# A change to a kernel

A Trainium2 kernel in raw Bass. Each change is traced through the code before it is run; then its result is given, and at the end why.

## The inputs

From the reference program:

~~~python
D_MODEL = 1024
BATCH = 1
SEQ = 1024
DEPTH = 1
HEAD_DIM = 64
N_HEADS_SB = 4
N_HEADS_DIL = 4
N_HEADS_FOX = 4
W_SB = N_HEADS_SB * HEAD_DIM
W_DIL = N_HEADS_DIL * HEAD_DIM
W_FOX = N_HEADS_FOX * HEAD_DIM
CONV_WIDTH = D_MODEL - W_SB - W_DIL - W_FOX
N_CONV_GROUPS = 4
CONV_K = 3
DIL_PATTERNS = ((128, 1), (512, 4), (2048, 16))
BLOCK_Q = 128
REL_BUCKETS = 32
REL_MAX_DIST = 2048
D_FF = ((8 * D_MODEL + 3 * 256 - 1) // (3 * 256)) * 256
PROJ_WIDTH = 3 * W_SB + 3 * W_DIL + 3 * W_FOX + 3 * CONV_WIDTH + N_HEADS_FOX
DN_ALPHA = (2 * DEPTH) ** 0.25
DN_BETA = (8 * DEPTH) ** -0.25
LN_EPS = 1e-5
kernel_name = "hybrid_parallel_sb_dilated_fox_shortconv"
_drawn_inputs = setup_inputs
def setup_inputs(seed: int = 0) -> dict:
    key = jax.random.key(seed)
    ks = jax.random.split(key, 13)
    f32 = jnp.float32
    nrm = lambda k, shape, s: jax.random.normal(k, shape, f32) * s
    return {
        "x": jax.random.normal(ks[0], (BATCH, SEQ, D_MODEL), f32),
        "w_in": nrm(ks[1], (DEPTH, D_MODEL, PROJ_WIDTH), D_MODEL ** -0.5),
        "f_bias": 1.0 + nrm(ks[2], (DEPTH, N_HEADS_FOX), 0.1),
        "conv_w": nrm(ks[3], (DEPTH, CONV_K, CONV_WIDTH), CONV_K ** -0.5),
        "w_out": nrm(ks[4], (DEPTH, D_MODEL, D_MODEL), D_MODEL ** -0.5 * DN_BETA),
        "rel_bias": nrm(ks[5], (REL_BUCKETS, N_HEADS_DIL), 0.1),
        "ln1_g": 1.0 + nrm(ks[6], (DEPTH, D_MODEL), 0.02),
        "ln1_b": nrm(ks[7], (DEPTH, D_MODEL), 0.02),
        "w_gate": nrm(ks[8], (DEPTH, D_MODEL, D_FF), D_MODEL ** -0.5),
        "w_up": nrm(ks[9], (DEPTH, D_MODEL, D_FF), D_MODEL ** -0.5),
        "w_down": nrm(ks[10], (DEPTH, D_FF, D_MODEL), D_FF ** -0.5 * DN_BETA),
        "ln2_g": 1.0 + nrm(ks[11], (DEPTH, D_MODEL), 0.02),
        "ln2_b": nrm(ks[12], (DEPTH, D_MODEL), 0.02),
    }
def setup_inputs(seed=0):
    import zlib
    import numpy as np
    out = dict(_drawn_inputs(seed))
    spreads = {}
    factors = {'f_bias': 53.888, 'rel_bias': 8.0, 'ln1_b': 2.751, 'ln2_g': 8.015, 'ln2_b': 8.174}
    for name, (base, spread) in spreads.items():
        noise = np.random.default_rng([zlib.crc32(name.encode()), seed]).standard_normal(out[name].shape)
        drawn = base * np.exp(spread * noise) if base else spread * noise
        out[name] = __import__('jax').numpy.asarray(drawn.astype(out[name].dtype))
    for name, factor in factors.items():
        out[name] = (out[name] * factor).astype(out[name].dtype)
    return out
~~~

## The kernel

This version passes the check below. Parts that the changes do not touch are left out, as marked.

~~~python
from contextlib import ExitStack
import concourse.bass as bass
import numpy as np
from concourse import mybir
F32 = mybir.dt.float32
F32R = mybir.dt.float32r
BF16 = mybir.dt.bfloat16
ACT = mybir.ActivationFunctionType
ALU = mybir.AluOpType
P = 128
S = 1024
D = 1024
KC = D // P
ST = S // P
HALF = 512
HD = 64
SCALE = HD ** -0.5
FF = 2816
FC = FF // P
GROUPS = FC // 2
PAIRED = (GROUPS - 3) // 2
GATES = 4
W_KIND = 3 * 256
CONV0 = 3 * W_KIND
GATE0 = CONV0 + 3 * 256
ALPHA = 2.0 ** 0.25
EPS = 1e-5
MASKED = 1e30
BUCKETS, MAX_DIST = 32, 2048
SB, DIL, FOX = 0, 1, 2
VW = 192
TAB = 1279
TOEP = 1152
def bucket_starts():
    d = np.arange(S)
    exact = BUCKETS // 2
    nf = np.maximum(d, 1).astype(np.float32)
    large = exact + (np.log(nf / np.float32(exact)) / np.float32(np.log(MAX_DIST / exact))
                     * np.float32(BUCKETS - exact)).astype(np.int32)
    b = np.where(d < exact, d, np.minimum(large, BUCKETS - 1))
    return [(int(k), int(np.argmax(b == k))) for k in range(BUCKETS) if (b == k).any()]
def layer(nc, x, w_in, f_bias, conv_w, w_out, rel_bias, ln1_g, ln1_b, w_gate, w_up, w_down,
          ln2_g, ln2_b, out):
    x, out = x[0], out[0]
    w_in, w_out, w_gate, w_up, w_down = w_in[0], w_out[0], w_gate[0], w_up[0], w_down[0]
    qk_scr = nc.dram_tensor("qk_scr", [6, 2, P, 2, S], F32, kind="Internal").ap()
    v_scr = nc.dram_tensor("v_scr", [6, P, 2, ST, VW], F32, kind="Internal").ap()
    tab_scr = nc.dram_tensor("tab_scr", [4, TAB], F32, kind="Internal").ap()
    cum_scr = nc.dram_tensor("cum_scr", [4, S], F32, kind="Internal").ap()
    X_Q = 2 * ST
    KIND_Q = 12
    PROJ_UNITS = 6 * 3
    CONV_ORDER = [("b", 0), ("c", 0), ("b", 1), ("h", 0), ("c", 1), ("h", 1), ("f", 0)]
    CONV_COL = {"b": CONV0, "c": CONV0 + 256, "h": CONV0 + 512}
    STEPS = [(pr, h, g) for pr in range(6) for h in range(2) for g in (0, 2, 1, 3)]
    NS = len(STEPS)
    CUM = [0]
    for _, _, g in STEPS:
        CUM.append(CUM[-1] + g + 1)
    QUANTA = [(s, j) for s in range(NS) for j in range(STEPS[s][2] + 1)]
    TILES = [(s, a) for s in range(2, NS) for a in range(2)]
    def on_dve(s, a):
        return kind(s) == SB and STEPS[s][2] >= 2 and a == 1
    def finished(s, a, dve):
        return sum(on_dve(r, b) == dve for r in range(s + 1) for b in range(2) if (r, b) <= (s, a))
    def start(s, a):
        return CUM[s - 2] + min(a, STEPS[s - 2][2])
    def kind(s):
        return STEPS[s][0] // 2
    def width(s):
        return (2 * STEPS[s][2] + 2) * P
    persistent, early, attn, late = ExitStack(), ExitStack(), ExitStack(), ExitStack()
    with persistent:
        def sb(stack, name, shape, dt=F32):
            return stack.enter_context(nc.sbuf_tensor(name, shape, dt))
        def sem(name):
            return persistent.enter_context(nc.semaphore(name))
        act_hi = sb(persistent, "act_hi", [P, KC, S], F32R)
        act_lo = sb(persistent, "act_lo", [P, KC, S], F32R)
        ident = sb(persistent, "ident", [P, P])
        ident_bf = sb(persistent, "ident_bf", [P, P], BF16)
        eps_t = sb(persistent, "eps_t", [P, 1])
        to_attn = ExitStack()
        q_st, kh_st, kl_st, v_t = [], [], [], []
        def stacks(stack, par):
            for lst, nm in ((q_st, "q_st"), (kh_st, "kh_st"), (kl_st, "kl_st")):
                lst.append([sb(stack, f"{nm}{par}{h}", [P, S], F32R) for h in range(2)])
            v_t.append(sb(stack, f"v_t{par}", [P, 2, ST, VW], F32R))
        stacks(to_attn, 0)
        conv_out = sb(to_attn, "conv_out", [P, 2, S])
        masks = sb(to_attn, "masks", [P, 2, 2, 256], BF16)
        raw = sb(early, "raw", [P, 3, D])
        w_hi = sb(early, "w_hi", [P, 3, D], F32R)
        w_lo = sb(early, "w_lo", [P, 3, D], F32R)
        stg = sb(early, "stg", [P, 4, 2, HALF], F32R)
        stg_v = sb(early, "stg_v", [P, 2, 2, 2, 2, VW], F32R)
        scratch = sb(early, "scratch", [P, 4, D])
        conv_u = sb(early, "conv_u", [P, S + 2])
        gate_f = sb(early, "gate_f", [GATES, S])
        gate_e = sb(early, "gate_e", [GATES, S])
        conv_wt = sb(early, "conv_wt", [P, 3, 2])
        rel_t = sb(early, "rel_t", [4, BUCKETS])
        fb_t = sb(early, "fb_t", [4, 1])
# ... lines 104 to 107 left out
        rest = [sb(attn, f"rest{n}", [P, 2, S]) for n in range(2)]
        pt_hi = sb(attn, "pt_hi", [P, 3, 2, 256], F32R)
        pt_lo = sb(attn, "pt_lo", [P, 3, 2, 256], F32R)
        bias_t = sb(attn, "bias_t", [P, 2, TOEP])
        negmax = sb(attn, "negmax", [P, 8])
        den = sb(attn, "den", [P, 8])
        rden = sb(attn, "rden", [P, 8])
# ... lines 115 to 130 left out
        psA = persistent.enter_context(nc.psum_tensor("psA", [P, 4, HALF], F32))
        psB = persistent.enter_context(nc.psum_tensor("psB", [P, 4, HALF], F32))
# ... lines 133 to 137 left out
        q_done, q_hi, q_lo = sem("q_done"), sem("q_hi"), sem("q_lo")
        stored_qk = [sem(f"stored_qk{i}") for i in range(4)]
        stored_v = [sem(f"stored_v{i}") for i in range(2)]
        gap_zeroed = sem("gap_zeroed")
        tab_ready, tab_stored = sem("tab_ready"), sem("tab_stored")
        conv_done, conv_act, conv_dve = sem("conv_done"), sem("conv_act"), sem("conv_dve")
        conv_ready = sem("conv_ready")
        gate_step = sem("gate_step")
        cum_ready, cum_stored = sem("cum_ready"), sem("cum_stored")
        qkv_loaded = [sem("qkv_loaded0"), sem("qkv_loaded1")]
        bias_loaded = [sem("bias_loaded0"), sem("bias_loaded1")]
        z_ready, z_read_act, z_read_dve = sem("z_ready"), sem("z_read_act"), sem("z_read_dve")
        exp_done, rden_ready, probs_ready = sem("exp_done"), sem("rden_ready"), sem("probs_ready")
        probs_ready_dve = sem("probs_ready_dve")
        rest_scanned = sem("rest_scanned")
        pt_ready, pt_hi_done, pt_lo_done = sem("pt_ready"), sem("pt_hi_done"), sem("pt_lo_done")
        pv_done, o_hi, o_lo = sem("pv_done"), sem("o_hi"), sem("o_lo")
        conv_split = sem("conv_split")
        raw3_loaded = [sem(f"raw3_loaded{i}") for i in range(3)]
        w3hi_ready, w3lo_ready = sem("w3hi_ready"), sem("w3lo_ready")
# ... lines 158 to 166 left out
        def in_unit(col):
            return w_in[:, col].rearrange("(k p) n -> p k n", p=P)
        def as_chunks(slot):
            return slot.rearrange("p (k n) -> p k n", k=KC)
        block = persistent.enter_context(nc.Block())
        @block.sync
        def _(sp):
# ... lines 174 to 180 left out
            QK_COL = [0, 256, 128, 384]
            def load_qk(col, slot):
                sp.dma_start(as_chunks(raw[:, slot, :]), in_unit(col)).then_inc(raw_loaded[slot], 16)
            def load_v(kind_i, half, slot):
                rows = w_in[half * HALF:(half + 1) * HALF, bass.ds(kind_i * W_KIND + 512, 256)]
                sp.dma_start(raw[:, slot, :].rearrange("p (k n) -> p k n", k=4),
                             rows.rearrange("(k p) n -> p k n", p=P)).then_inc(raw_loaded[slot], 16)
# ... lines 188 to 197 left out
            with sp.Fori(0, 3) as i:
                for c in range(6):
# ... lines 200 to 215 left out
                    elif c == 5:
                        for v in range(4):
                            sp.wait_ge(q_lo, 12 * i + (X_Q + 8 + v + 1))
                            for pr in range(2):
                                sp.dma_start(
                                    v_scr[bass.ds(2 * i + pr, 1), :, :, 2 * v:2 * v + 2, :]
                                    .rearrange("a p t s n -> (a p) t (s n)"),
                                    stg_v[:, v % 2, :, pr, :, :].rearrange("p t s n -> p t (s n)").bitcast(F32))\
                                  .then_inc(stored_v[v % 2], 16)
            for c in range(3, 7):
                u = PROJ_UNITS + c
# ... lines 227 to 242 left out
            def load_pair(pr):
                par = pr % 2
                for h in range(2):
                    for which, part, stride, dst in ((0, 0, S, q_st), (1, 0, 0, kh_st), (1, 1, 0, kl_st)):
                        at = ((pr * 2 + which) * P + h * HD) * 2 * S + part * S
                        sp.dma_start(dst[par][h][:, :].bitcast(F32),
                                     bass.AP(qk_scr.tensor, at, [[stride, 2], [2 * S, HD], [1, S]]))\
                          .then_inc(qkv_loaded[par], 16)
                sp.dma_start(v_t[par][:, :, :, :].bitcast(F32), v_scr[pr]).then_inc(qkv_loaded[par], 16)
            def load_bias(hd):
                if hd < 8:
                    src = bass.AP(tab_scr.tensor, (hd - 4) * TAB, [[1, P], [1, TOEP]])
                    dst = bias_t[:, hd % 2, :]
                else:
                    src = bass.AP(cum_scr.tensor, (hd - 8) * S, [[0, P], [1, S]])
                    dst = bias_t[:, hd % 2, 0:S]
                sp.dma_start(dst, src).then_inc(bias_loaded[hd % 2], 16)
            load_pair(0)
            sp.wait_ge(tab_stored, 16)
            sp.wait_ge(cum_ready, 1)
            sp.dma_start(cum_scr, gate_e[:, :]).then_inc(cum_stored, 16)
            sp.wait_ge(cum_stored, 16)
            sp.wait_ge(conv_ready, 4)
# ... lines 266 to 268 left out
            for pr in range(2, 6):
                sp.wait_ge(pv_done, CUM[8 * (pr - 1)])
                load_pair(pr)
                for hd in (2 * pr, 2 * pr + 1) if pr > 2 else ():
                    sp.wait_ge(z_read_dve, 8 * (hd - 2 - 4) + 8)
                    load_bias(hd)
            sp.wait_ge(pv_done, CUM[8 * 5])
            def slot_free(u):
                if isinstance(u, int) and u < 3:
                    return
                sp.wait_ge(w3hi_ready, u - 2)
                sp.wait_ge(w3lo_ready, u - 2)
# ... lines 281 to 295 left out
            def load_gu(u, slot, w, chunk):
                slot_free(u)
                sp.dma_start(as_chunks(raw3[:, slot, :]),
                             w[:, bass.ds(chunk * P, P)].rearrange("(k p) n -> p k n", p=P))\
                  .then_inc(raw3_loaded[slot], 16)
            def load_dn(u, slot, chunk):
                slot_free(u)
                sp.dma_start(raw3[:, slot, :], w_down[bass.ds(chunk * P, P), :])\
                  .then_inc(raw3_loaded[slot], 16)
# ... lines 305 to 307 left out
            def load_group(it, j):
                at = 12 + 6 * j
                load_gu(12 * it + at, at % 3, w_gate, 4 * it + (2 * j + 2))
                load_gu(12 * it + (at + 1), (at + 1) % 3, w_up, 4 * it + (2 * j + 2))
                load_dn(12 * it + (at + 2), (at + 2) % 3, 4 * it + 2 * j)
                load_dn(12 * it + (at + 3), (at + 3) % 3, 4 * it + (2 * j + 1))
                load_gu(12 * it + (at + 4), (at + 4) % 3, w_gate, 4 * it + (2 * j + 3))
                load_gu(12 * it + (at + 5), (at + 5) % 3, w_up, 4 * it + (2 * j + 3))
# ... lines 316 to 337 left out
        def _(pool):
            pool.memset(ident[:, :], 0.0).then_inc(consts_ready, 1)
            pool.wait_ge(consts_ready, 1)
            pool.affine_select(out=ident[:, :], in_=ident[:, :], compare_op=ALU.not_equal, fill=1.0,
                               base=0, pattern=[[-1, P]], channel_multiplier=1).then_inc(consts_ready, 1)
            pool.memset(stg_v[:, :, :, :, :, HD:P].rearrange("p s t r k n -> p (s t r k) n").bitcast(F32),
                        0.0).then_inc(gap_zeroed, 1)
            pool.memset(conv_u[:, 0:2], 0.0).then_inc(gap_zeroed, 1)
            pool.memset(eps_t[:, :], EPS).then_inc(gap_zeroed, 1)
            pool.wait_ge(consts_ready, 2)
            pool.tensor_copy(ident_bf[:, :], ident[:, :]).then_inc(consts_ready, 1)
            pool.memset(masks[:, :, :, :].rearrange("p a b n -> p (a b n)"), 0.0).then_inc(consts_ready, 1)
            pool.wait_ge(consts_ready, 4)
            for strict in range(2):
                for a in range(2):
# ... lines 353 to 356 left out
            def split_lo(u, slot, n_loaded):
                pool.wait_ge(raw_loaded[slot], n_loaded)
                pool.wait_ge(whi_ready, u + 1)
                pool.tensor_tensor(w_lo[:, slot, :], raw[:, slot, :], w_hi[:, slot, :].bitcast(F32),
                                   ALU.subtract).then_inc(wlo_ready, 1)
            with pool.Fori(0, 3) as i:
                for c in range(6):
# ... lines 364 to 367 left out
            for ch in range(2):
                pool.wait_ge(q_hi, X_Q + 3 * KIND_Q + ch + 1)
                pool.tensor_tensor(act_lo[:, 6 + ch, :], conv_out[:, ch, :],
                                   act_hi[:, 6 + ch, :].bitcast(F32), ALU.subtract).then_inc(conv_split, 1)
            def probabilities(s, a):
                t, W = 2 * s + a, width(s)
                p = probs[s % 3][:, a, 0:W]
                if kind(s) == SB:
                    pool.wait_ge(rest_scanned, t + 1)
                    pool.tensor_tensor(p[:, 0:W - 1], p[:, 0:W - 1], rest[s % 2][:, a, 1:W], ALU.mult)\
                        .then_inc(probs_ready, 1)
                else:
                    pool.wait_ge(rden_ready, t - 32 + 1)
                    pool.tensor_tensor(p, p, rden[:, t % 8:t % 8 + 1].broadcast_to([P, W]), ALU.mult)\
                        .then_inc(probs_ready, 1)
            def split3_lo(u, slot, n_loaded):
                pool.wait_ge(raw3_loaded[slot % 3], n_loaded)
                pool.wait_ge(w3hi_ready, u + 1)
                pool.tensor_tensor(w3_lo[:, slot, :], raw3[:, slot % 3, :], w3_hi[:, slot, :].bitcast(F32),
                                   ALU.subtract).then_inc(w3lo_ready, 1)
            for s in range(NS):
                for a in range(2):
                    if not on_dve(s, a):
                        probabilities(s, a)
            for u in range(12):
                split3_lo(u, u % 6, 16 * (u // 3 + 1))
            with pool.Fori(0, PAIRED) as it:
                for c in range(12):
# ... lines 396 to 399 left out
        def _(act):
            def split_hi(slot, n_loaded):
                act.wait_ge(raw_loaded[slot], n_loaded)
                act.activation(w_hi[:, slot, :], raw[:, slot, :], ACT.Copy).then_inc(whi_ready, 1)
            for Q in range(X_Q):
                st, h = divmod(Q, 2)
# ... lines 406 to 410 left out
                   .then_inc(q_hi, 1)
            for c in (1, 2):
                split_hi(c, 16)
            act.wait_ge(gap_zeroed, 1)
            with act.Fori(0, 3) as i:
                for c in range(6):
                    if c < 4:
                        for n in range(2):
                            Q = 2 * c + n
# ... lines 420 to 424 left out
                    elif c == 5:
                        for v in range(4):
                            act.wait_ge(q_done, 12 * i + (X_Q + 8 + v + 1))
                            if v >= 2:
                                act.wait_ge(stored_v[v % 2], 64 * i + 32)
                            for pr in range(2):
                                op = act.activation(
                                    stg_v[:, v % 2, 0, pr, :, :]
                                    .rearrange("p s (w n) -> p s w n", n=HD)[:, :, 0:3:2, :],
                                    psA[:, v, :].rearrange("p (s r w n) -> p s r w n", s=2, r=2, w=2)
                                    [:, :, pr, :, :], ACT.Copy)
                            op.then_inc(q_hi, 1)
# ... lines 437 to 443 left out
            for c, (what, ch) in enumerate(CONV_ORDER):
                for n in range(2):
# ... lines 446 to 455 left out
                    act.activation(conv_b[:, ch, cols] if what == "b" else conv_c[:, cols], bank,
                                   ACT.Copy).then_inc(conv_act, 1)
                if c + 3 < len(CONV_ORDER):
                    u = PROJ_UNITS + c + 3
# ... lines 460 to 462 left out
            def softmax_part(s, a):
                t, W = 2 * s + a, width(s)
                p = probs[s % 3][:, a, 0:W]
                if kind(s) == SB:
                    z = psA[:, 2 * a:2 * a + 2, :].rearrange("p b n -> p (b n)")[:, 0:W]
                    if s >= 3:
                        act.wait_ge(pt_ready, CUM[s - 2])
                    elif s == 2:
                        act.wait_ge(conv_split, 2)
                    act.wait_ge(z_ready, t + 1)
                    act.activation(p, z, ACT.Sigmoid, scale=-1.0)
                    if s >= 2:
                        if on_dve(s - 2, a):
                            act.wait_ge(probs_ready_dve, finished(s - 2, a, True))
                        else:
                            act.wait_ge(probs_ready, finished(s - 2, a, False))
                    act.activation(rest[s % 2][:, a, 0:W], z, ACT.Sigmoid).then_inc(z_read_act, 1)
                else:
                    act.wait_ge(z_read_dve, t - 32 + 1)
                    act.activation(p, p, ACT.Exp, bias=negmax[:, t % 8:t % 8 + 1], scale=-1.0,
                                   accum_out=den[:, t % 8:t % 8 + 1]).then_inc(exp_done, 1)
            def transposed_hi(s, j):
                k = CUM[s] + j
                act.wait_ge(pt_ready, k + 1)
                if k >= 3:
                    act.wait_ge(pv_done, k - 2)
                act.activation(pt_hi[:, k % 3, :, :].rearrange("p b n -> p (b n)"), psB[:, k % 2, :],
                               ACT.Copy).then_inc(pt_hi_done, 1)
            def mixed_hi(s):
                pr, h, g = STEPS[s]
                act.wait_ge(pv_done, CUM[s + 1])
                lanes = slice(h * HD, (h + 1) * HD)
                act.activation(act_hi[lanes, pr, g * 256:(g + 1) * 256], psB[lanes, 2 + s % 2, 0:256],
                               ACT.Copy).then_inc(o_hi, 1)
            def split3_hi(slot, n_loaded):
                act.wait_ge(raw3_loaded[slot % 3], n_loaded)
                act.activation(w3_hi[:, slot, :], raw3[:, slot % 3, :], ACT.Copy).then_inc(w3hi_ready, 1)
            for s in range(2):
                for a in range(2):
                    softmax_part(s, a)
                if s == 0:
                    for ch in range(2):
                        act.wait_ge(conv_ready, 2 * ch + 2)
                        act.activation(act_hi[:, 6 + ch, :], conv_out[:, ch, :], ACT.Copy)\
                           .then_inc(q_hi, 1)
            act.activation(gate_e[:, :], gate_f[:, :], ACT.Abs).then_inc(gate_step, 1)
            act.wait_ge(gate_step, 3)
            act.activation(gate_e[:, :], gate_e[:, :], ACT.Exp, scale=-1.0).then_inc(gate_step, 1)
            act.wait_ge(gate_step, 4)
            act.activation(gate_e[:, :], gate_e[:, :], ACT.Ln, bias=1.0).then_inc(gate_step, 1)
            for k, (s, j) in enumerate(QUANTA):
                transposed_hi(s, j)
                for r, a in TILES:
                    if start(r, a) + (0 if kind(r) == SB else 1) == k:
                        softmax_part(r, a)
                for r in range(NS):
                    if CUM[r + 1] + 1 == k:
                        mixed_hi(r)
                if CUM[NS - 2] <= k < CUM[NS - 2] + 3:
                    split3_hi(k - CUM[NS - 2], 16)
            mixed_hi(NS - 1)
            def split3(u):
                if u >= 6:
                    act.wait_ge(wo_done, ST if u < 10 else 2 * ST)
                split3_hi(u % 6, 16 * (u // 3 + 1))
            def ln_root(n, st):
                act.wait_ge(ln_stats, n + 1)
                act.activation(std[:, st % 2, 0:1], mv[:, st % 2, 1:2], ACT.Sqrt, bias=eps_t[:, 0:1])\
                   .then_inc(ln_std, 1)
            def x1_hi_part(st):
                for h in range(2):
                    q = 2 * st + h
                    act.wait_ge(x1_t, q + 1)
                    act.activation(act_hi[:, 4 * h:4 * h + 4, st * P:(st + 1) * P],
                                   psB[:, q % 4, :].rearrange("p (k n) -> p k n", k=4), ACT.Copy)\
                       .then_inc(x1_hi, 1)
                act.activation(y[:, st, :], y[:, st, :], ACT.Copy, scale=ALPHA).then_inc(x1_scaled, 1)
            for u in range(3, 10):
                split3(u)
# ... lines 542 to 546 left out
            for u in range(10, 14):
                split3(u)
            def gated_unit(n_gu, par, ch):
                for n in range(2):
                    act.wait_ge(gu_done, n_gu + n + 1)
                    act.activation(silu_t[:, n, :], psA[:, 2 * n, :], ACT.Silu).then_inc(silu_done, 1)
                for n in range(2):
                    act.wait_ge(h_done, n_gu + n + 1)
                    act.activation(h_hi[:, par, ch, n * HALF:(n + 1) * HALF], h_t[:, n, :], ACT.Copy)\
                       .then_inc(hhi_done, 1)
            gated_unit(0, 0, 0)
            gated_unit(2, 0, 1)
            def group(it, j):
                for m in range(3):
                    for c in range(2):
                        u = 12 + 6 * j + 2 * m + 2 + c
                        split3_hi(u % 6, 64 * it + 16 * (u // 3 + 1))
                    if m != 1:
                        gated_unit(8 * it + (4 + 4 * j + m), (j + 1) % 2, m // 2)
# ... lines 566 to 576 left out
        def _(dve):
            chained = [0]
            def chain(op):
                chained[0] += 1
                op.then_inc(dve_step, 1)
                dve.wait_ge(dve_step, chained[0])
            for Q in range(X_Q):
# ... lines 584 to 586 left out
                dve.tensor_tensor(act_lo[part], psA[:, Q % 4, :].rearrange("p (k n) -> p k n", k=4),
                                  act_hi[part].bitcast(F32), ALU.subtract).then_inc(q_lo, 1)
            tab = conv_out[0:4].rearrange("p a n -> p (a n)")[:, 0:TAB]
            base = conv_u[0:4, 2:2 + S]
# ... lines 591 to 602 left out
                chain(dve.tensor_scalar(tab[:, lo + TAB - S:hi + 1 + TAB - S:step], base[:, lo:hi + 1:step],
                                        -float(np.log(count)), None, ALU.add))
            dve.memset(base, 0.0).then_inc(tab_ready, 1)
            dve.wait_ge(gap_zeroed, 1)
            with dve.Fori(0, 3) as i:
                for c in range(4):
                    for n in range(2):
                        Q = 2 * c + n
# ... lines 611 to 619 left out
                for v in range(4):
                    dve.wait_ge(q_hi, 12 * i + (X_Q + 8 + v + 1))
                    for pr in range(2):
                        heads = [stg_v[:, v % 2, part, pr, :, :]
                                 .rearrange("p s (w n) -> p s w n", n=HD)[:, :, 0:3:2, :]
                                 for part in range(2)]
                        op = dve.tensor_tensor(
                            heads[1], psA[:, v, :].rearrange("p (s r w n) -> p s r w n", s=2, r=2, w=2)
                            [:, :, pr, :, :], heads[0].bitcast(F32), ALU.subtract)
                    op.then_inc(q_lo, 1)
            dve.wait_ge(tab_stored, 16)
            dve.wait_ge(gap_zeroed, 3)
            n_act = {("c", 0): 2, ("c", 1): 6}
            for c, (what, ch) in enumerate(CONV_ORDER):
                if what != "h":
# ... lines 635 to 652 left out
            def scores_min(s, a):
# ... lines 654 to 664 left out
                dve.wait_ge(z_ready, t + 1)
                dve.wait_ge(pt_ready, CUM[s - 2])
                if g == 0 and a == 0:
                    dve.wait_ge(bias_loaded[hd % 2], 16 * ((hd - 4) // 2 + 1))
# ... lines 669 to 672 left out
            def shares(s, a):
                t, W = 2 * s + a, width(s)
                if kind(s) == SB:
                    r = rest[s % 2][:, a, 0:W]
                    dve.wait_ge(z_read_act, t + 1)
                    dve.tensor_tensor_scan(r[:, ::-1], r[:, ::-1], r[:, ::-1], 1.0, ALU.mult, ALU.bypass)\
                       .then_inc(rest_scanned, 1)
                    if on_dve(s, a):
                        p = probs[s % 3][:, a, 0:W - 1]
                        dve.wait_ge(rest_scanned, t + 1)
                        dve.tensor_tensor(p, p, r[:, 1:W], ALU.mult).then_inc(probs_ready_dve, 1)
                else:
                    c = slice(t % 8, t % 8 + 1)
                    dve.wait_ge(exp_done, t - 32 + 1)
                    dve.reciprocal(rden[:, c], den[:, c]).then_inc(rden_ready, 1)
            def transposed_lo(s, j):
                k = CUM[s] + j
                dve.wait_ge(pt_hi_done, k + 1)
                dve.tensor_tensor(pt_lo[:, k % 3, :, :].rearrange("p b n -> p (b n)"), psB[:, k % 2, :],
                                  pt_hi[:, k % 3, :, :].rearrange("p b n -> p (b n)").bitcast(F32),
                                  ALU.subtract).then_inc(pt_lo_done, 1)
            def mixed_lo(s):
                pr, h, g = STEPS[s]
                dve.wait_ge(o_hi, s + 1)
                lanes = slice(h * HD, (h + 1) * HD)
                dve.tensor_tensor(act_lo[lanes, pr, g * 256:(g + 1) * 256], psB[lanes, 2 + s % 2, 0:256],
                                  act_hi[lanes, pr, g * 256:(g + 1) * 256].bitcast(F32), ALU.subtract)\
                   .then_inc(o_lo, 1)
            for s in range(2):
                for a in range(2):
                    shares(s, a)
# ... lines 704 to 708 left out
            for k, (s, j) in enumerate(QUANTA):
# ... lines 710 to 715 left out
                        shares(r, a)
                for r in range(NS):
                    if CUM[r + 1] + 1 == k:
                        mixed_lo(r)
            mixed_lo(NS - 1)
            ln_chained = [0]
            def ln_chain(op):
                ln_chained[0] += 1
                op.then_inc(ln_step, 1)
                dve.wait_ge(ln_step, ln_chained[0])
            def ln_moments(st):
                for n in range(2):
                    op = dve.bn_stats(stats[:, st % 2, n, :], y[:, st, n * HALF:(n + 1) * HALF])
                ln_chain(op)
                dve.bn_aggr(mv[:, st % 2, :], stats[:, st % 2, :, :]).then_inc(ln_stats, 1)
            def ln_finish(n, st, parts=1):
                dve.wait_ge(ln_std, n + 1)
                dve.wait_ge(ln_stats, n + 1)
                ln_chain(dve.reciprocal(std[:, st % 2, 1:2], std[:, st % 2, 0:1]))
                yt = y[:, st, :]
                ln_chain(dve.scalar_tensor_tensor(out=yt, in0=yt, scalar=mv[:, st % 2, 0:1],
                                                  in1=gb[:, 0, :], op0=ALU.subtract, op1=ALU.mult))
                for part in range(parts):
                    cols = slice(part * D // parts, (part + 1) * D // parts)
                    dve.scalar_tensor_tensor(out=yt[:, cols], in0=yt[:, cols], scalar=std[:, st % 2, 1:2],
                                             in1=gb[:, 1, cols], op0=ALU.mult, op1=ALU.add)\
                       .then_inc(ln_done, 1)
            def x1_lo_part(st):
                for h in range(2):
                    q = 2 * st + h
                    part = (slice(None), slice(4 * h, 4 * h + 4), slice(st * P, (st + 1) * P))
                    dve.wait_ge(x1_hi, q + 1)
                    dve.tensor_tensor(act_lo[part], psB[:, q % 4, :].rearrange("p (k n) -> p k n", k=4),
                                      act_hi[part].bitcast(F32), ALU.subtract).then_inc(psb_drained, 1)
# ... lines 750 to 768 left out
            def gated_unit(n_gu, par, ch):
                for n in range(2):
                    dve.wait_ge(silu_done, n_gu + n + 1)
                    if not (isinstance(n_gu, int) and n_gu == 0):
                        dve.wait_ge(hlo_done, n_gu + (n - 1))
                    dve.tensor_tensor(h_t[:, n, :], psA[:, 2 * n + 1, :], silu_t[:, n, :], ALU.mult)\
                       .then_inc(h_done, 1)
                for n in range(2):
                    cols = slice(n * HALF, (n + 1) * HALF)
                    dve.wait_ge(hhi_done, n_gu + n + 1)
                    dve.tensor_tensor(h_lo[:, par, ch, cols], h_t[:, n, :],
                                      h_hi[:, par, ch, cols].bitcast(F32), ALU.subtract).then_inc(hlo_done, 1)
            def add_down(n_dn, st, nh):
                q = 2 * st + nh
                dve.wait_ge(dn_done, n_dn + q + 1)
                yp = y[:, st, nh * HALF:(nh + 1) * HALF]
                dve.tensor_tensor(yp, yp, psB[:, q % 4, :], ALU.add).then_inc(psb_drained, 1)
# ... lines 786 to 788 left out
            def group(it, j):
                gated_unit(8 * it + (4 + 4 * j), (j + 1) % 2, 0)
                for q in range(16):
                    add_down(32 * it + 16 * j, q // 2, q % 2)
                gated_unit(8 * it + (4 + 4 * j + 2), (j + 1) % 2, 1)
# ... lines 794 to 812 left out
        def _(pe):
            def product(dst, w, v, first, last):
                pe.matmul(dst, w[0], v[0], start=first, stop=False)
                pe.matmul(dst, w[0], v[1], start=False, stop=False)
                return pe.matmul(dst, w[1], v[0], start=False, stop=last)
            def act_cols(k, cols):
                return act_hi[:, k, cols], act_lo[:, k, cols]
# ... lines 820 to 831 left out
            def unit_w(slot):
                return [as_chunks(w[:, slot, :]) for w in (w_hi, w_lo)]
            def feature_major(dst, slot, n):
                w = unit_w(slot)
                for k in range(KC):
                    op = product(dst, (w[0][:, k, :], w[1][:, k, :]),
                                 act_cols(k, slice(n * HALF, (n + 1) * HALF)), k == 0, k == KC - 1)
                return op
            pe.wait_ge(q_lo, X_Q)
            with pe.Fori(0, 3) as i:
                for c in range(4):
                    pe.wait_ge(wlo_ready, 6 * i + (c + 1))
                    for n in range(2):
                        Q = 2 * c + n
# ... lines 846 to 898 left out
            def transposes(s, j):
# ... lines 900 to 905 left out
                for a in range(2):
                    if j == 0:
                        if on_dve(s, a):
                            pe.wait_ge(probs_ready_dve, finished(s, a, True))
                        else:
                            pe.wait_ge(probs_ready, finished(s, a, False))
                    for b in range(2):
                        kb = 2 * j + b
# ... lines 914 to 916 left out
            def values(s, j):
                pr, h, g = STEPS[s]
                k = CUM[s] + j
                if j == 0 and s >= 2:
                    pe.wait_ge(o_lo, s - 1)
                pe.wait_ge(pt_lo_done, k + 1)
                for b in range(2):
                    v = [v_t[pr % 2][:, part, 2 * j + b, h * HD:h * HD + P] for part in range(2)]
                    op = product(psB[:, 2 + s % 2, 0:256], v, (pt_hi[:, k % 3, b, :], pt_lo[:, k % 3, b, :]),
                                 j == 0 and b == 0, j == g and b == 1)
                op.then_inc(pv_done, 1)
            for s in range(2):
                for a in range(2):
# ... lines 930 to 939 left out
            pe.wait_ge(conv_split, 2)
            pe.wait_ge(o_lo, NS)
            pe.wait_ge(z_read_dve, 64)
            def x1_transposes(st):
                pe.wait_ge(ln_done, st + 1)
                for h in range(2):
                    q = 2 * st + h
                    if q >= 4:
                        pe.wait_ge(psb_drained, q - 3)
                    for k in range(4):
                        c = 4 * h + k
                        op = pe.transpose(psB[:, q % 4, k * P:(k + 1) * P], y[:, st, c * P:(c + 1) * P],
                                          ident[:, :])
                    op.then_inc(x1_t, 1)
# ... lines 954 to 969 left out
            def gated_part(slot, n, m):
                w = [as_chunks(t[:, slot + m, :]) for t in (w3_hi, w3_lo)]
                for k in range(KC):
                    op = product(psA[:, 2 * n + m, :], (w[0][:, k, :], w[1][:, k, :]),
                                 act_cols(k, slice(n * HALF, (n + 1) * HALF)), k == 0, k == KC - 1)
                return op
            def gate_up(u, slot, n_gu, halves=range(2)):
                pe.wait_ge(w3lo_ready, u + 2)
                for n in halves:
                    if not (isinstance(n_gu, int) and n_gu == 0):
                        pe.wait_ge(h_done, n_gu + (n - 1))
                    gated_part(slot, n, 0)
                    gated_part(slot, n, 1).then_inc(gu_done, 1)
            def down(u, slot, n_dn, par, n_h):
                pe.wait_ge(w3lo_ready, u + 2)
                pe.wait_ge(hlo_done, n_h)
                for q in range(16):
                    st, nh = divmod(q, 2)
                    pe.wait_ge(psb_drained, n_dn + (X_Q + q - 3))
                    for ch in range(2):
                        w = [t[:, slot + ch, nh * HALF:(nh + 1) * HALF] for t in (w3_hi, w3_lo)]
                        cols = slice(st * P, (st + 1) * P)
                        op = product(psB[:, q % 4, :], (h_hi[:, par, ch, cols], h_lo[:, par, ch, cols]), w,
                                     ch == 0, ch == 1)
                    op.then_inc(dn_done, 1)
# ... lines 995 to 1004 left out
            def group(it, j):
                at = 12 + 6 * j
                gate_up(12 * it + at, 0, 8 * it + (4 + 4 * j))
                down(12 * it + (at + 2), 2, 32 * it + 16 * j, j % 2, 8 * it + (4 + 4 * j))
                gate_up(12 * it + (at + 4), 4, 8 * it + (4 + 4 * j + 2))
# ... lines 1010 to 1015 left out
            def last_down(q, ch):
                st, nh = divmod(q, 2)
                slot, par, c = (4, 5, 0, 1)[ch], 1 - ch // 2, ch % 2
                w = [t[:, slot, nh * HALF:(nh + 1) * HALF] for t in (w3_hi, w3_lo)]
                cols = slice(st * P, (st + 1) * P)
                return product(psB[:, q % 4, :], (h_hi[:, par, c, cols], h_lo[:, par, c, cols]), w,
                               ch == 0, ch == 3)
# ... lines 1023 to 1038 left out
_NAMES = ["x", "w_in", "f_bias", "conv_w", "w_out", "rel_bias", "ln1_g", "ln1_b", "w_gate", "w_up",
          "w_down", "ln2_g", "ln2_b"]
def kernel(**inputs):
# ... lines 1042 to 1047 left out
    for name in _NAMES:
        a = _np.ascontiguousarray(inputs[name])
        arrays[f"in_{name}"] = a
        args.append(nc.dram_tensor(f"in_{name}", a.shape, _mybir.dt.from_np(a.dtype),
                                   kind="ExternalInput").ap())
    args.append(nc.dram_tensor("out_x", (1, S, D), F32, kind="ExternalOutput").ap())
# ... lines 1054 to 1057 left out
~~~

## The check

Each version is built for the chip and then run in the instruction-level simulator with its race detector on. The run must end, and the outputs must be finite and agree with the reference within bounds. A version can fail by a data race, a semaphore race, a deadlock, NaN or inf, wrong values, a read of memory that it has not written, or a refusal by the build. The simulator fills memory that was never written with NaN and refuses most reads of bytes that still belong to an earlier tile.

## Change 1, to the kernel above

~~~diff
--- before.py
+++ after.py
@@ -28,7 +28,7 @@
 MASKED = 1e30
 BUCKETS, MAX_DIST = 32, 2048
 SB, DIL, FOX = 0, 1, 2
-VW = 192
+VW = 4 * HD
 TAB = 1279
 TOEP = 1152
 def bucket_starts():
@@ -44,7 +44,7 @@
     x, out = x[0], out[0]
     w_in, w_out, w_gate, w_up, w_down = w_in[0], w_out[0], w_gate[0], w_up[0], w_down[0]
     qk_scr = nc.dram_tensor("qk_scr", [6, 2, P, 2, S], F32, kind="Internal").ap()
-    v_scr = nc.dram_tensor("v_scr", [6, P, 2, ST, VW], F32, kind="Internal").ap()
+    v_scr = nc.dram_tensor("v_scr", [6, P, ST, VW], F32, kind="Internal").ap()
     tab_scr = nc.dram_tensor("tab_scr", [4, TAB], F32, kind="Internal").ap()
     cum_scr = nc.dram_tensor("cum_scr", [4, S], F32, kind="Internal").ap()
     X_Q = 2 * ST
@@ -85,19 +85,19 @@
         def stacks(stack, par):
             for lst, nm in ((q_st, "q_st"), (kh_st, "kh_st"), (kl_st, "kl_st")):
                 lst.append([sb(stack, f"{nm}{par}{h}", [P, S], F32R) for h in range(2)])
-            v_t.append(sb(stack, f"v_t{par}", [P, 2, ST, VW], F32R))
+            v_t.append(sb(stack, f"v_t{par}", [P, ST, VW], F32R))
         stacks(to_attn, 0)
+        gate_f = sb(to_attn, "gate_f", [GATES, S])
+        gate_e = sb(to_attn, "gate_e", [GATES, S])
         conv_out = sb(to_attn, "conv_out", [P, 2, S])
         masks = sb(to_attn, "masks", [P, 2, 2, 256], BF16)
         raw = sb(early, "raw", [P, 3, D])
         w_hi = sb(early, "w_hi", [P, 3, D], F32R)
         w_lo = sb(early, "w_lo", [P, 3, D], F32R)
         stg = sb(early, "stg", [P, 4, 2, HALF], F32R)
-        stg_v = sb(early, "stg_v", [P, 2, 2, 2, 2, VW], F32R)
+        stg_v = sb(early, "stg_v", [P, 2, 2, 2, VW], F32R)
         scratch = sb(early, "scratch", [P, 4, D])
         conv_u = sb(early, "conv_u", [P, S + 2])
-        gate_f = sb(early, "gate_f", [GATES, S])
-        gate_e = sb(early, "gate_e", [GATES, S])
         conv_wt = sb(early, "conv_wt", [P, 3, 2])
         rel_t = sb(early, "rel_t", [4, BUCKETS])
         fb_t = sb(early, "fb_t", [4, 1])
@@ -108,6 +108,7 @@
         rest = [sb(attn, f"rest{n}", [P, 2, S]) for n in range(2)]
         pt_hi = sb(attn, "pt_hi", [P, 3, 2, 256], F32R)
         pt_lo = sb(attn, "pt_lo", [P, 3, 2, 256], F32R)
+        o_sum = sb(attn, "o_sum", [P, 256])
         bias_t = sb(attn, "bias_t", [P, 2, TOEP])
         negmax = sb(attn, "negmax", [P, 8])
         den = sb(attn, "den", [P, 8])
@@ -138,7 +139,7 @@
         q_done, q_hi, q_lo = sem("q_done"), sem("q_hi"), sem("q_lo")
         stored_qk = [sem(f"stored_qk{i}") for i in range(4)]
         stored_v = [sem(f"stored_v{i}") for i in range(2)]
-        gap_zeroed = sem("gap_zeroed")
+        pads_ready = sem("pads_ready")
         tab_ready, tab_stored = sem("tab_ready"), sem("tab_stored")
         conv_done, conv_act, conv_dve = sem("conv_done"), sem("conv_act"), sem("conv_dve")
         conv_ready = sem("conv_ready")
@@ -151,7 +152,8 @@
         probs_ready_dve = sem("probs_ready_dve")
         rest_scanned = sem("rest_scanned")
         pt_ready, pt_hi_done, pt_lo_done = sem("pt_ready"), sem("pt_hi_done"), sem("pt_lo_done")
-        pv_done, o_hi, o_lo = sem("pv_done"), sem("o_hi"), sem("o_lo")
+        pv_done, o_moved, o_added = sem("pv_done"), sem("o_moved"), sem("o_added")
+        o_hi, o_lo = sem("o_hi"), sem("o_lo")
         conv_split = sem("conv_split")
         raw3_loaded = [sem(f"raw3_loaded{i}") for i in range(3)]
         w3hi_ready, w3lo_ready = sem("w3hi_ready"), sem("w3lo_ready")
@@ -218,9 +220,9 @@
                             sp.wait_ge(q_lo, 12 * i + (X_Q + 8 + v + 1))
                             for pr in range(2):
                                 sp.dma_start(
-                                    v_scr[bass.ds(2 * i + pr, 1), :, :, 2 * v:2 * v + 2, :]
-                                    .rearrange("a p t s n -> (a p) t (s n)"),
-                                    stg_v[:, v % 2, :, pr, :, :].rearrange("p t s n -> p t (s n)").bitcast(F32))\
+                                    v_scr[bass.ds(2 * i + pr, 1), :, 2 * v:2 * v + 2, :]
+                                    .rearrange("a p s n -> (a p) (s n)"),
+                                    stg_v[:, v % 2, pr, :, :].rearrange("p s n -> p (s n)").bitcast(F32))\
                                   .then_inc(stored_v[v % 2], 16)
             for c in range(3, 7):
                 u = PROJ_UNITS + c
@@ -248,7 +250,7 @@
                         sp.dma_start(dst[par][h][:, :].bitcast(F32),
                                      bass.AP(qk_scr.tensor, at, [[stride, 2], [2 * S, HD], [1, S]]))\
                           .then_inc(qkv_loaded[par], 16)
-                sp.dma_start(v_t[par][:, :, :, :].bitcast(F32), v_scr[pr]).then_inc(qkv_loaded[par], 16)
+                sp.dma_start(v_t[par][:, :, :].bitcast(F32), v_scr[pr]).then_inc(qkv_loaded[par], 16)
             def load_bias(hd):
                 if hd < 8:
                     src = bass.AP(tab_scr.tensor, (hd - 4) * TAB, [[1, P], [1, TOEP]])
@@ -340,10 +342,8 @@
             pool.wait_ge(consts_ready, 1)
             pool.affine_select(out=ident[:, :], in_=ident[:, :], compare_op=ALU.not_equal, fill=1.0,
                                base=0, pattern=[[-1, P]], channel_multiplier=1).then_inc(consts_ready, 1)
-            pool.memset(stg_v[:, :, :, :, :, HD:P].rearrange("p s t r k n -> p (s t r k) n").bitcast(F32),
-                        0.0).then_inc(gap_zeroed, 1)
-            pool.memset(conv_u[:, 0:2], 0.0).then_inc(gap_zeroed, 1)
-            pool.memset(eps_t[:, :], EPS).then_inc(gap_zeroed, 1)
+            pool.memset(conv_u[:, 0:2], 0.0).then_inc(pads_ready, 1)
+            pool.memset(eps_t[:, :], EPS).then_inc(pads_ready, 1)
             pool.wait_ge(consts_ready, 2)
             pool.tensor_copy(ident_bf[:, :], ident[:, :]).then_inc(consts_ready, 1)
             pool.memset(masks[:, :, :, :].rearrange("p a b n -> p (a b n)"), 0.0).then_inc(consts_ready, 1)
@@ -380,6 +380,14 @@
                     pool.wait_ge(rden_ready, t - 32 + 1)
                     pool.tensor_tensor(p, p, rden[:, t % 8:t % 8 + 1].broadcast_to([P, W]), ALU.mult)\
                         .then_inc(probs_ready, 1)
+            def mixed_lo(s):
+                pr, h, g = STEPS[s]
+                pool.wait_ge(o_hi, s + 1)
+                lanes = slice(h * HD, (h + 1) * HD)
+                pool.tensor_tensor(act_lo[lanes, pr, g * 256:(g + 1) * 256], o_sum[lanes, :],
+                                   act_hi[lanes, pr, g * 256:(g + 1) * 256].bitcast(F32), ALU.subtract)\
+                    .then_inc(o_lo, 1)
+                pool.wait_ge(o_lo, s + 1)
             def split3_lo(u, slot, n_loaded):
                 pool.wait_ge(raw3_loaded[slot % 3], n_loaded)
                 pool.wait_ge(w3hi_ready, u + 1)
@@ -389,6 +397,12 @@
                 for a in range(2):
                     if not on_dve(s, a):
                         probabilities(s, a)
+                    if s >= 2 and a == 0:
+                        pool.wait_ge(probs_ready, finished(s, 0, False))
+                        mixed_lo(s - 2)
+            pool.wait_ge(probs_ready, finished(NS - 1, 1, False))
+            mixed_lo(NS - 2)
+            mixed_lo(NS - 1)
             for u in range(12):
                 split3_lo(u, u % 6, 16 * (u // 3 + 1))
             with pool.Fori(0, PAIRED) as it:
@@ -411,7 +425,6 @@
                    .then_inc(q_hi, 1)
             for c in (1, 2):
                 split_hi(c, 16)
-            act.wait_ge(gap_zeroed, 1)
             with act.Fori(0, 3) as i:
                 for c in range(6):
                     if c < 4:
@@ -429,8 +442,8 @@
                                 act.wait_ge(stored_v[v % 2], 64 * i + 32)
                             for pr in range(2):
                                 op = act.activation(
-                                    stg_v[:, v % 2, 0, pr, :, :]
-                                    .rearrange("p s (w n) -> p s w n", n=HD)[:, :, 0:3:2, :],
+                                    stg_v[:, v % 2, pr, :, :]
+                                    .rearrange("p s (w n) -> p s w n", n=HD)[:, :, 0:4:3, :],
                                     psA[:, v, :].rearrange("p (s r w n) -> p s r w n", s=2, r=2, w=2)
                                     [:, :, pr, :, :], ACT.Copy)
                             op.then_inc(q_hi, 1)
@@ -488,12 +501,19 @@
                     act.wait_ge(pv_done, k - 2)
                 act.activation(pt_hi[:, k % 3, :, :].rearrange("p b n -> p (b n)"), psB[:, k % 2, :],
                                ACT.Copy).then_inc(pt_hi_done, 1)
+            def mixed_move(s):
+                _, h, _ = STEPS[s]
+                act.wait_ge(pv_done, CUM[s + 1])
+                if s >= 1:
+                    act.wait_ge(o_lo, s)
+                act.activation(o_sum[h * HD:(h + 1) * HD, :], psB[(1 - h) * HD:(2 - h) * HD, 2 + s % 2, 0:256],
+                               ACT.Copy).then_inc(o_moved, 1)
             def mixed_hi(s):
                 pr, h, g = STEPS[s]
-                act.wait_ge(pv_done, CUM[s + 1])
+                act.wait_ge(o_added, s + 1)
                 lanes = slice(h * HD, (h + 1) * HD)
-                act.activation(act_hi[lanes, pr, g * 256:(g + 1) * 256], psB[lanes, 2 + s % 2, 0:256],
-                               ACT.Copy).then_inc(o_hi, 1)
+                act.activation(act_hi[lanes, pr, g * 256:(g + 1) * 256], o_sum[lanes, :], ACT.Copy)\
+                   .then_inc(o_hi, 1)
             def split3_hi(slot, n_loaded):
                 act.wait_ge(raw3_loaded[slot % 3], n_loaded)
                 act.activation(w3_hi[:, slot, :], raw3[:, slot % 3, :], ACT.Copy).then_inc(w3hi_ready, 1)
@@ -516,10 +536,14 @@
                     if start(r, a) + (0 if kind(r) == SB else 1) == k:
                         softmax_part(r, a)
                 for r in range(NS):
+                    if CUM[r + 1] + 2 == k:
+                        mixed_hi(r)
                     if CUM[r + 1] + 1 == k:
-                        mixed_hi(r)
+                        mixed_move(r)
                 if CUM[NS - 2] <= k < CUM[NS - 2] + 3:
                     split3_hi(k - CUM[NS - 2], 16)
+            mixed_hi(NS - 2)
+            mixed_move(NS - 1)
             mixed_hi(NS - 1)
             def split3(u):
                 if u >= 6:
@@ -603,7 +627,6 @@
                 chain(dve.tensor_scalar(tab[:, lo + TAB - S:hi + 1 + TAB - S:step], base[:, lo:hi + 1:step],
                                         -float(np.log(count)), None, ALU.add))
             dve.memset(base, 0.0).then_inc(tab_ready, 1)
-            dve.wait_ge(gap_zeroed, 1)
             with dve.Fori(0, 3) as i:
                 for c in range(4):
                     for n in range(2):
@@ -620,15 +643,13 @@
                 for v in range(4):
                     dve.wait_ge(q_hi, 12 * i + (X_Q + 8 + v + 1))
                     for pr in range(2):
-                        heads = [stg_v[:, v % 2, part, pr, :, :]
-                                 .rearrange("p s (w n) -> p s w n", n=HD)[:, :, 0:3:2, :]
-                                 for part in range(2)]
+                        parts = stg_v[:, v % 2, pr, :, :].rearrange("p s (w n) -> p s w n", n=HD)
                         op = dve.tensor_tensor(
-                            heads[1], psA[:, v, :].rearrange("p (s r w n) -> p s r w n", s=2, r=2, w=2)
-                            [:, :, pr, :, :], heads[0].bitcast(F32), ALU.subtract)
+                            parts[:, :, 1:3, :], psA[:, v, :].rearrange("p (s r w n) -> p s r w n", s=2, r=2, w=2)
+                            [:, :, pr, :, :], parts[:, :, 0:4:3, :].bitcast(F32), ALU.subtract)
                     op.then_inc(q_lo, 1)
             dve.wait_ge(tab_stored, 16)
-            dve.wait_ge(gap_zeroed, 3)
+            dve.wait_ge(pads_ready, 2)
             n_act = {("c", 0): 2, ("c", 1): 6}
             for c, (what, ch) in enumerate(CONV_ORDER):
                 if what != "h":
@@ -691,13 +712,11 @@
                 dve.tensor_tensor(pt_lo[:, k % 3, :, :].rearrange("p b n -> p (b n)"), psB[:, k % 2, :],
                                   pt_hi[:, k % 3, :, :].rearrange("p b n -> p (b n)").bitcast(F32),
                                   ALU.subtract).then_inc(pt_lo_done, 1)
-            def mixed_lo(s):
-                pr, h, g = STEPS[s]
-                dve.wait_ge(o_hi, s + 1)
-                lanes = slice(h * HD, (h + 1) * HD)
-                dve.tensor_tensor(act_lo[lanes, pr, g * 256:(g + 1) * 256], psB[lanes, 2 + s % 2, 0:256],
-                                  act_hi[lanes, pr, g * 256:(g + 1) * 256].bitcast(F32), ALU.subtract)\
-                   .then_inc(o_lo, 1)
+            def mixed_add(s):
+                lanes = slice(STEPS[s][1] * HD, (STEPS[s][1] + 1) * HD)
+                dve.wait_ge(o_moved, s + 1)
+                dve.tensor_tensor(o_sum[lanes, :], o_sum[lanes, :], psB[lanes, 2 + s % 2, 0:256], ALU.add)\
+                   .then_inc(o_added, 1)
             for s in range(2):
                 for a in range(2):
                     shares(s, a)
@@ -716,8 +735,8 @@
                         shares(r, a)
                 for r in range(NS):
                     if CUM[r + 1] + 1 == k:
-                        mixed_lo(r)
-            mixed_lo(NS - 1)
+                        mixed_add(r)
+            mixed_add(NS - 1)
             ln_chained = [0]
             def ln_chain(op):
                 ln_chained[0] += 1
@@ -918,12 +937,13 @@
                 pr, h, g = STEPS[s]
                 k = CUM[s] + j
                 if j == 0 and s >= 2:
-                    pe.wait_ge(o_lo, s - 1)
+                    pe.wait_ge(o_added, s - 1)
                 pe.wait_ge(pt_lo_done, k + 1)
                 for b in range(2):
-                    v = [v_t[pr % 2][:, part, 2 * j + b, h * HD:h * HD + P] for part in range(2)]
-                    op = product(psB[:, 2 + s % 2, 0:256], v, (pt_hi[:, k % 3, b, :], pt_lo[:, k % 3, b, :]),
-                                 j == 0 and b == 0, j == g and b == 1)
+                    v = v_t[pr % 2][:, 2 * j + b, h * P:(h + 1) * P]
+                    o = psB[:, 2 + s % 2, 0:256]
+                    pe.matmul(o, v, pt_hi[:, k % 3, b, :], start=j == 0 and b == 0, stop=False)
+                    op = pe.matmul(o, v, pt_lo[:, k % 3, b, :], start=False, stop=j == g and b == 1)
                 op.then_inc(pv_done, 1)
             for s in range(2):
                 for a in range(2):
~~~

### Trace

1. Hunks in order.
 - `VW` goes 192→256. `v_scr`, `v_t` and `stg_v` lose the hi/lo axis.
 - `gate_f` and `gate_e` move from `early` to `to_attn`. `o_sum` [P, 256] is new in `attn`.
 - `gap_zeroed` becomes `pads_ready`, with the `stg_v` memset and two waits gone. `o_moved` and `o_added` are new.
 - The V stores and V load are reshaped.
 - Pool gains `mixed_lo(s-2)` inside the probabilities loop, plus a tail.
 - ACT writes V blocks `0:4:3`. `mixed_move` is new, and `mixed_hi` reads `o_sum` one quantum later.
 - DVE writes V blocks `1:3` and runs `mixed_add`.
 - PE's `values` uses two matmuls per block and waits on `o_added`.

2. V layout. Each 256-wide row has four 64-wide blocks. `0:4:3` names 0 and 3 (hi of heads 0 and 1); `1:3` names 1 and 2 (their lo). `h * P:(h + 1) * P` gives [hi0, lo0] for h=0 and [lo1, hi1] for h=1. All four blocks are written, so the removed memset leaves no unwritten bytes. `stg_v[:, v % 2, pr]` is [P, 2, 256], 512 values, matching `2 * v:2 * v + 2`. Closed.

3. Arithmetic. The two matmuls give V_hi·(p_hi+p_lo) on partitions of `lanes` and V_lo·(p_hi+p_lo) on the other half. `mixed_move` takes the other half to `o_sum[lanes]`; `mixed_add` adds the `lanes` half. For h=0, ACT reads PSUM partitions 64–127 and writes SBUF 0–63. Both are 64-partition spans taken from dim 0. `mixed_add` has one PSUM input and one SBUF input, within the PSUM page's one-PSUM-input limit. Pool's `mixed_lo` touches only SBUF, as required of GpSimd. The values are right.

4. `pads_ready` counts. Two increments remain, and `dve.wait_ge(pads_ready, 2)` needs both. The removed waits with value 1 guarded only the deleted memset. Closed.

5. `o_sum` reuse. ACT's `mixed_move(s)` waits `o_lo >= s`, so Pool has finished step s-1. DVE waits `o_moved`, ACT waits `o_added`, Pool waits `o_hi`. PE's bank `2 + s % 2` is freed by `o_added >= s - 1`, and `mixed_add` follows `mixed_move`, so both readers are done. No race here.

6. Does the space still fit? In bytes per partition, for the attention phase:
 - persistent: `act_hi` and `act_lo` 65536, `ident` 512, `ident_bf` 256, `eps_t` 4, making 66308.
 - `to_attn` before: six stacks 24576, `v_t0` 12288, `conv_out` 8192, `masks` 2048, making 47104.
 - `attn` before: `rest` 16384, `pt_hi` and `pt_lo` 12288, `bias_t` 9216, three small tiles 96, making 37984 printed.

 Lines 104 to 107 are left out. Still, `v_t[par]` and `q_st[par]` need a second set of stacks (36864), and `probs[s % 3][:, a, 0:W]` with W up to 1024 needs three [P, 2, S] tiles, 24576 in fp32. Before total: 66308 + 47104 + 37984 + 61440 = 212836.

 The Trainium skill's SBUF page gives 224 KiB active minus 16 KiB descriptor scratch, about 208 KiB, or 212992. The passing kernel fits with 156 bytes left.

7. The change: two `v_t` sets save 4096 each, minus 8192. The gates now live through attention, plus 8192, because a [4, S] tile takes its bytes on all partitions. `o_sum` adds 1024. The net is +1024, so 213860, over 212992 by 868. The `early` phase is smaller and does not matter. If the second stacks and `probs` have the sizes their uses require and the limit is 208 KiB, allocation fails while the kernel is built. The one softness is that those declarations are among the left-out lines.

8. Does the moved Pool work keep progress? Take s=17: STEPS[17] is pr 2, h 0, g 2, kind DIL, so `on_dve(17, 1)` is false and Pool owns both halves. CUM[16]=40, CUM[17]=41. Pool runs `probabilities(17, 0)`, then `mixed_lo(15)` waits `o_hi >= 16`. ACT issues `mixed_hi(15)` at k = CUM[16]+2 = 42, after `transposed_hi` for k=41 and k=42. k=41 is quantum (17, 0), which waits `pt_ready >= 42`. PE's `transposes(17, 0)` waits in its printed `j == 0` branch for `probs_ready` of a=0 and of a=1. Pool writes a=1 only after `mixed_lo(15)`. The cycle is Pool → ACT → PE → Pool.

9. Are earlier steps hit? In SB, s=5 (g=2, after g=0) would form the same shape, but `on_dve(5, 1)` is true, so Pool does not owe a=1. s=3 (g=3, after g=1) has k = CUM[2]+2 = CUM[3], and a=1 is again on DVE. At s=2, k = CUM[1]+2 = 3, still inside step 1. SB passes; the first DIL step of this kind stalls on every schedule. The engine queues are in order, so nothing steps past it.

10. Late buffers over the moved names. The declarations of `raw3` and `w3_hi` are left out, so their exact overlap with `gate_f` cannot be placed. The gates' last use is the `cum_scr` store, waited on by `cum_stored` long before those loads. Nothing found.

11. Ranking. Two faults stand. The space overrun of 868 bytes would be met at build, before any instruction runs; it depends on sizes inferred for the left-out declarations and on the limit of about 208 KiB. The cycle at step 17 is certain from the printed waits, but is reached only if the build succeeds. Since the old total sits 156 bytes under the limit and the change adds 1024, the forecast is a refusal for lack of space, with a deadlock as the close second.

Verdict before the run: the build refuses it (chance of passing: 3 in 100).

### Result

The version deadlocked.

~~~text
DeadlockException: Deadlock detected!
simulate(): machine quiescent with 42 timeline(s) still parked — deadlock:
  core 0 I-1724: parked on SemWait { wait: SyncWait { sync_type: semaphore, id: 142, ant_name: Some("pt_ready"), wait_mode: sem_ge_imm, wait_value: Some(42), wait_reg: None }, receive_overhead_ns: 4 }
  core 0 I-2934: parked on SemWait { wait: SyncWait { sync_type: semaphore, id: 143, ant_name: Some("pt_hi_done"), wait_mode: sem_ge_imm, wait_value: Some(42), wait_reg: None }, receive_overhead_ns: 7 }
  core 0 I-308: parked on SemWait { wait: SyncWait { sync_type: semaphore, id: 145, ant_name: Some("pv_done"), wait_mode: sem_ge_imm, wait_value: Some(40), wait_reg: None }, receive_overhead_ns: 0 }
  core 0 I-5582: parked on SemWait { wait: SyncWait { sync_type: semaphore, id: 139, ant_name: Some("probs_ready"), wait_mode: sem_ge_imm, wait_value: Some(28), wait_reg: None }, receive_overhead_ns: 29 }
[cut]
~~~

## Trying a fix

Step 8 found it: `pt_ready` 42 is `transposed_hi(17, 0)`, and `probs_ready` 28 is `finished(17, 1, False)`. Pool's wait belongs after a=1. Separately, `mixed_hi(NS - 2)` runs twice: in the loop at k = CUM[47] + 2 = 118, below 120, and after it.

~~~diff
--- before.py
+++ after.py
@@ -398,6 +398,6 @@
                     if not on_dve(s, a):
                         probabilities(s, a)
-                    if s >= 2 and a == 0:
-                        pool.wait_ge(probs_ready, finished(s, 0, False))
+                    if s >= 2 and a == 1:
+                        pool.wait_ge(probs_ready, finished(s, 1, False))
                         mixed_lo(s - 2)
             pool.wait_ge(probs_ready, finished(NS - 1, 1, False))
@@ -543,5 +543,4 @@
                 if CUM[NS - 2] <= k < CUM[NS - 2] + 3:
                     split3_hi(k - CUM[NS - 2], 16)
-            mixed_hi(NS - 2)
             mixed_move(NS - 1)
             mixed_hi(NS - 1)
~~~

`mixed_hi(s - 2)` is issued at CUM[s-1] + 2, at most CUM[s] + 1, so it needs probabilities only up to step s, all now written before Pool waits. `mixed_move(s - 1)` comes later on ACT, so its `o_lo` wait closes no cycle. Dropping the second `mixed_hi(NS - 2)` brings `o_hi` to exactly NS, so `mixed_lo(NS - 1)` cannot start early. Left-out schedules, and buffers that share moved addresses, remain the risk. Chance of passing: 80 in 100.

The patched version passed the check.

The run confirms that both hunks together pass the check; it was not run on a chip, and neither hunk was tested alone. The patch cures the circle by order: Pool writes both halves before it waits on `o_hi`. It gives up the chance for `mixed_lo(s - 2)` to run between the halves of step s, and keeps the rest of the change. No run had shown the second `mixed_hi(NS - 2)` as a fault.

## Why change 1 failed

The rule comes from the code: each instruction stream is in order, and a wait must not precede, in its own stream, an increment that the awaited result depends on. Before the change, `mixed_lo` ran on DVE, right behind ACT's `mixed_hi`, and Pool's `probabilities` waited on `rest_scanned` and `rden_ready` alone, never on `o_hi`. A chip would hang too, since the same semaphores close the circle (not run).

The second rule is about counts: `mixed_lo(s)` takes `o_hi >= s + 1` as proof that step s is ready, so each step may increment `o_hi` once. Before the change the loop and the tail named different steps.

The trace in hindsight. Steps 8 and 9 had the true cycle, down to k=41 and k=42. Step 11 was wrong to rank it second: "the space overrun of 868 bytes would be met at build".

Steps 6 and 7 filled in sizes for tiles whose declarations are left out and took "about 208 KiB" as exact; the build accepted the version, so that sum or limit is false. The 868-byte margin rested on inference, whereas every wait of the cycle is printed; PE's increment of `pt_ready` is among the left-out lines.

Step 5 closed "No race here" without visiting the tail, `mixed_hi(NS - 2)`, which the loop already issues. The duplicate lifts `o_hi` to 48 early, and `mixed_lo(47)` could read `o_sum` before step 47 is ready (not run). The patched version lacks both faults.

To carry over. When a wait on a downstream result is put between two halves that one engine produces, check whether the consumer needs both halves before it can yield that result. Rank a cycle traced through printed waits above a narrow space overrun built on inferred sizes.
